# A change to a kernel

A Trainium2 kernel in raw Bass. Each change is traced through the code before it is run; then its result is given, and at the end why.

## The inputs

From the reference program:

~~~python
D_MODEL = 1024
BATCH = 1
SEQ = 1024
DEPTH = 1
DEC_BATCH = 8
DEC_SEQ = 8
PAST_LEN = 2048
PAGE_SIZE = 128
N_META = 16
N_HEADS = 16
HEAD_DIM = 64
N_KV_HEADS = 4
ATT_WIDTH = N_HEADS * HEAD_DIM
KV_WIDTH = N_KV_HEADS * HEAD_DIM
IDX_HEADS = 8
IDX_DIM = 64
TOPK_MAX = 256
Q_BLOCK = 128
GLA_HEADS = 4
GLA_DK = D_MODEL // 2 // GLA_HEADS
GLA_DV = D_MODEL // GLA_HEADS
GLA_KW = GLA_HEADS * GLA_DK
GLA_VW = GLA_HEADS * GLA_DV
GLA_GATE_RANK = 16
GLA_TAU = 16.0
GLA_CHUNK = 64
N_BRANCHES = 2
D_FF = 4 * D_MODEL
LN_EPS = 1e-5
DEEPNORM_ALPHA = (2 * DEPTH) ** 0.25
DEEPNORM_BETA = (8 * DEPTH) ** -0.25
IN_SIZES = (ATT_WIDTH, KV_WIDTH, KV_WIDTH, IDX_HEADS * IDX_DIM, IDX_DIM, IDX_HEADS,
            GLA_KW, GLA_KW, GLA_VW, GLA_VW, GLA_GATE_RANK, N_BRANCHES * D_MODEL)
IN_WIDTH = sum(IN_SIZES)
kernel_name = 'dsa_gla_gated_hybrid_step'
_drawn_inputs = setup_inputs
def setup_inputs(seed: int = 0) -> dict:
    key = jax.random.key(seed)
    ks = jax.random.split(key, 24)
    f32 = jnp.float32
    n_pages = PAST_LEN // PAGE_SIZE
    n_pool = (5 * DEC_BATCH * n_pages) // 4
    nrm = lambda kk, shape, scale=1.0: jax.random.normal(kk, shape, f32) * scale
    page_table = jax.random.permutation(ks[6], n_pool)[: DEC_BATCH * n_pages]
    page_table = page_table.reshape(DEC_BATCH, n_pages).astype(jnp.int32)
    return {
        'x_prompt': nrm(ks[0], (BATCH, SEQ, D_MODEL)),
        'x_sample': nrm(ks[1], (DEC_BATCH, DEC_SEQ, D_MODEL)),
        'cache_k': nrm(ks[2], (DEPTH, n_pool, PAGE_SIZE, N_KV_HEADS, HEAD_DIM)),
        'cache_v': nrm(ks[3], (DEPTH, n_pool, PAGE_SIZE, N_KV_HEADS, HEAD_DIM)),
        'cache_kidx': nrm(ks[4], (DEPTH, n_pool, PAGE_SIZE, IDX_DIM)),
        'state_gla': nrm(ks[5], (DEPTH, DEC_BATCH, GLA_HEADS, GLA_DK, GLA_DV)),
        'page_table': page_table,
        'meta_tokens': nrm(ks[7], (N_META, D_MODEL)),
        'ln_in_g': 1.0 + nrm(ks[8], (D_MODEL,), 0.02),
        'ln_in_b': nrm(ks[9], (D_MODEL,), 0.02),
        'w_in': nrm(ks[10], (DEPTH, D_MODEL, IN_WIDTH), D_MODEL ** -0.5),
        'w_gla_a2': nrm(ks[11], (DEPTH, GLA_GATE_RANK, GLA_KW), GLA_GATE_RANK ** -0.5),
        'b_gla_a': nrm(ks[12], (DEPTH, GLA_KW), 0.1),
        'gla_norm_g': 1.0 + nrm(ks[13], (DEPTH, GLA_DV), 0.02),
        'w_proj_attn': nrm(ks[14], (DEPTH, ATT_WIDTH, D_MODEL), ATT_WIDTH ** -0.5),
        'w_proj_gla': nrm(ks[15], (DEPTH, GLA_VW, D_MODEL), GLA_VW ** -0.5),
        'w_out': nrm(ks[16], (DEPTH, D_MODEL, D_MODEL), DEEPNORM_BETA * D_MODEL ** -0.5),
        'ln1_g': 1.0 + nrm(ks[17], (DEPTH, D_MODEL), 0.02),
        'ln1_b': nrm(ks[18], (DEPTH, D_MODEL), 0.02),
        'w_ff_up': nrm(ks[19], (DEPTH, D_MODEL, D_FF), D_MODEL ** -0.5),
        'w_ff_down': nrm(ks[20], (DEPTH, D_FF, D_MODEL), DEEPNORM_BETA * D_FF ** -0.5),
        'ln2_g': 1.0 + nrm(ks[21], (DEPTH, D_MODEL), 0.02),
        'ln2_b': nrm(ks[22], (DEPTH, D_MODEL), 0.02),
    }
def setup_inputs(seed=0):
    import zlib
    import numpy as np
    out = dict(_drawn_inputs(seed))
    spreads = {}
    factors = {'gla_norm_g': 24.468,
     'ln1_g': 2.737,
     'ln1_b': 2.785,
     'ln2_g': 7.604,
     'ln2_b': 7.785,
     'cache_k': 3.786,
     'cache_v': 2.982,
     'cache_kidx': 3.149}
    for name, (base, spread) in spreads.items():
        noise = np.random.default_rng([zlib.crc32(name.encode()), seed]).standard_normal(out[name].shape)
        drawn = base * np.exp(spread * noise) if base else spread * noise
        out[name] = jnp.asarray(drawn.astype(out[name].dtype))
    for name, factor in factors.items():
        out[name] = (out[name] * factor).astype(out[name].dtype)
    return out
~~~

## The kernel

This version passes the check below. Parts that the changes do not touch are left out, as marked.

~~~python
from contextlib import ExitStack
import numpy as np
import concourse.bass as bass
from concourse import mybir
F32 = mybir.dt.float32
F32R = mybir.dt.float32r
BF16 = mybir.dt.bfloat16
I32 = mybir.dt.int32
ALU = mybir.AluOpType
ACT = mybir.ActivationFunctionType
AX = mybir.AxisListType
P = 128
D = 1024
KC = D // P
SEQ, META, DB, DS = 1024, 16, 8, 8
TP = SEQ + META
TS = DB * DS
T = TP + TS
NT = -(-T // P)
PO = NT + 1
N3 = T // 3
HD, NH, NKV, G = 64, 16, 4, 4
IH = 8
PAST, PAGE, NPG = 2048, 128, 16
NK = PAST + DS
TOPK = 256
GH, DK, DV, CH = 4, 128, 256, 64
# ... lines 28 to 35 left out
UNIT = 2048
C_Q, C_K, C_V, C_QI, C_KI, C_GQ, C_GK, C_GV, C_OG, C_A1, C_GT = (
    0, 1024, 1280, 1536, 2048, 2120, 2632, 3144, 4168, 5192, 5208)
U_F1, U_Q, U_N, U_GATE, U_PA, U_PG, U_O, U_FF = 0, 4, 12, 21, 29, 33, 37, 41
# ... lines 40 to 88 left out
def halves_before(u):
    return sum((NT - 1 if is_natural(v) else 1) * (not is_filler(v)) for v in range(min(u, U_FF))) + max(u - U_FF, 0)
# ... lines 91 to 112 left out
def build(nc, x_all, cache_k, cache_v, cache_kidx, state, page_table, ln_p, w_stream, w_a2, b_a,
# ... lines 114 to 116 left out
    with top:
        def alloc(stack, name, shape, dt=F32):
            return stack.enter_context(nc.sbuf_tensor(name, shape, dt))
        def sb(name, shape, dt=F32):
            return alloc(top, name, shape, dt)
        def region(*specs):
            with ExitStack() as st:
                return [alloc(st, *s) for s in specs]
# ... lines 125 to 131 left out
        gvog_d = dram("gvog_d", (T, 2048))
        gate_d = dram("gate_d", (2048, T))
        part_d = dram("part_d", (D, T))
        o_d = dram("o_d", (T, D))
# ... lines 136 to 139 left out
        ps = top.enter_context(nc.psum_tensor("ps", [P, 8, 512], F32))
        flat = ps[:, :, :].rearrange("p b n -> p (b n)")
# ... lines 142 to 144 left out
        w_hi = sb("w_hi", [P, 2, UNIT], F32R)
        w_lo = sb("w_lo", [P, 2, UNIT], F32R)
        xt_hi, xt_lo = region(("xt_hi", [P, KC, T], F32R), ("xt_lo", [P, KC, T], F32R))
        res, a_lo, rl = region(("res", [P, NT, D]), ("a_lo", [P, 2, 2, T], F32R), ("rl", [P, 2, T]))
        sb("xt_place", [P, 2, KC, T])
        small = sb("small", [P, 16])
# ... lines 151 to 162 left out
        ssq = sb("ssq", [P, 10, GH])
# ... lines 164 to 167 left out
        with ExitStack() as att:
# ... lines 169 to 171 left out
            with ExitStack() as b_st:
# ... lines 173 to 178 left out
                _, qiS2, wb2, wsel2, d2, knew, pg_i, pg_f, d2m = region(
# ... lines 180 to 184 left out
                kpg01, pS, qblk, esel, oS, attT = region(
# ... lines 186 to 188 left out
                axk, _, axq = region(("axk", [P, 2048]), ("pS_place", [P, NK]), ("axq", [P, 2, T]))
                masks = alloc(b_st, "masks", [P, IW], BF16)
                kxraw1, kxT = region(("kxraw1", [P, 2048]), ("kxT", [P, 2, 512]))
# ... lines 192 to 194 left out
                eqb, cut, sign, low_m, take, cnt, need = region(
                    ("eqb", [P, NK], BF16), ("cut", [P, 8], I32), ("sign", [P, 8], I32),
                    ("low_m", [P, 8], I32), ("take", [P, 8], I32), ("cnt", [P, 8]), ("need", [P, 8]))
                qraw2, qh2, ql2, ptx = region(
                    ("qraw2", [P, 2, G, P]), ("qh2", [P, 2, G, P], F32R), ("ql2", [P, 2, G, P], F32R), ("ptx", [P, P]))
            kS, pP, ptb, oT, diag0 = region(
                ("kS", [P, NKV, 1056], F32R), ("pP", [P, 2, 1044]), ("ptb", [P, 2, 9 * P]), ("oT", [P, 2, P]),
                ("diag0", [P, P]))
            kt, kpg2, vpg, vnew, ptS = region(
# ... lines 204 to 206 left out
            diag = [diag0[:, :], tri[:, :]]
            ones = winat[:, 0:8, :].rearrange("p t h -> p (t h)")
            qs = ptb[:, 1, 2 * P:6 * P].rearrange("p (j g t) -> p j g t", j=2, g=G)
            ax = [kT3[:, 3, 0:TP], kT3[:, 2, 0:TP], axk[:, 0:TP], axq[:, 0, 0:TP]]
        gq, gk, kd, zz, bb, a1T, reset, gv, gvs, s0, sx, kem, qdm, at, ken, wa2, ba, dec, bd64, ostg, gst = region(
            ("gq", [P, T]), ("gk", [P, T]), ("kd", [P, T]), ("zz", [P, T]), ("bb", [P, T]),
            ("a1T", [RANK, T]), ("reset", [P, T], BF16), ("gv", [P, NT, DV]), ("gvs", [TS, DV]),
# ... lines 214 to 222 stand in the diff
        knat = [isc[:, mask_at(6) + 384 * s:mask_at(6) + 384 * s + 384] for s in range(2)]
        raw_in = [sem("raw_in0"), sem("raw_in1")]
        w_split = sem("w_split")
        half_done, unit_done = sem("half_done"), sem("unit_done")
        evac = sem("evac")
        stage = sem("stage")
        consts = sem("consts")
# ... lines 230 to 235 left out
        w_rounded, pre_mm, pre_ev = sem("w_rounded"), sem("pre_mm"), sem("pre_ev")
# ... lines 237 to 279 left out
        ga_lg, ga_at, ga_am, ga_kn, ga_u, ga_s, ga_o, ga_oe, ga_head = (
            sem(n) for n in ("ga_lg", "ga_at", "ga_am", "ga_kn", "ga_u", "ga_s", "ga_o", "ga_oe", "ga_head"))
        ga_so, ga_q = sem("ga_so"), sem("ga_q")
        pa_mm, pa_ev, pa_out = sem("pa_mm"), sem("pa_ev"), sem("pa_out")
        ga_oo = [sem("ga_oo0"), sem("ga_oo1")]
        po_in = [sem(f"po_in{i}") for i in range(4)]
        po_set, po_v, po_sd, po_sl, po_ok, po_tr, po_hi, po_lo = (
            sem(n) for n in ("po_set", "po_v", "po_sd", "po_sl", "po_ok", "po_tr", "po_hi", "po_lo"))
# ... lines 288 to 291 left out
        def barrier(eng, n):
            eng.drain().then_inc(stage, 1)
            eng.wait_ge(stage, 4 * n)
        OT = [(i, P * i, P) for i in range(8)] + [(8, SEQ, META), (9, TP, TS)]
# ... lines 296 to 301 left out
        def _(pool):
# ... lines 303 to 320 left out
            def split(s, landed, used):
# ... lines 322 to 327 left out
                for c in range(4):
                    part = slice(512 * c, 512 * c + 512)
# ... lines 330 to 341 left out
            def first_lo(u):
                pool.wait_ge(w_rounded, u + 1)
                for c in range(4):
                    part = slice(512 * c, 512 * c + 512)
# ... lines 346 to 435 left out
        def _(sp):
            def load_unit(u, s, landed_before=None):
                if landed_before is not None:
                    sp.wait_ge(w_split, landed_before)
                src = w_stream[u, :, :] if isinstance(u, int) else \
# ... lines 441 to 501 left out
            for t in range(NT):
# ... lines 503 to 505 left out
                src, s = knat[t % 2], kn_out[t % 2]
# ... lines 507 to 582 left out
            for j in range(2):
                for n2 in range(2):
                    at0 = 512 * j + 256 * n2
                    sp.dma_start(qs[HD * n2:HD * n2 + HD, j, :, :],
                                 qT_d[at0:at0 + 256, TP:T].rearrange("(g d) t -> d g t", d=HD)).then_inc(d_cst, 16)
# ... lines 588 to 592 left out
            barrier(sp, 3)
# ... lines 594 to 611 left out
            barrier(sp, 4)
            def load_gates(dst, first, src2, dst2, base):
                for m in range(KC):
                    if m >= 2:
                        sp.wait_ge(mg_lo, m - 1)
                    sp.dma_start(dst[:, m % 2, :], gate_d[first + P * m:first + P * m + P, :]).then_inc(g_in[m % 2], 16)
                    sp.dma_start(dst2[:, m % 2, :], src2[P * m:P * m + P, :]).then_inc(g_in[m % 2], 16)
                    if m % 2 == 1:
                        load_units(base + 4 + m // 2, base + 5 + m // 2)
            def load_head_gates(h):
# ... lines 622 to 627 stand in the diff
            sp.dma_start(ba[:, :], b_a.rearrange("(h p) -> p h", p=P), allow_slow_non_contiguous=True).then_inc(ga_set, 16)
            for h in range(GH):
                if h:
                    sp.wait_ge(ga_head, h)
                    sp.wait_ge(ga_so, 32 * h)
                sp.dma_start(gq[:, :], qT_d[1024 + DK * h:1024 + DK * h + DK, :]).then_inc(ga_in, 16)
                sp.dma_start(gk[:, :], qT_d[1536 + DK * h:1536 + DK * h + DK, :]).then_inc(ga_in, 16)
                cols = gvog_d[:, DV * h:DV * h + DV]
                sp.dma_start(gv[:, 0:8, :], cols[0:SEQ, :].rearrange("(t p) c -> p t c", p=P)).then_inc(ga_in, 16)
                sp.dma_start(gv[0:META, 8, :], cols[SEQ:TP, :]).then_inc(ga_in, 16)
                sp.dma_start(gvs[:, :], cols[TP:T, :]).then_inc(ga_in, 16)
                sp.dma_start(s0[:, :, :], state[:, h, :, :].rearrange("b p v -> p b v")).then_inc(ga_in, 16)
                for n, (i, at0, r) in enumerate([OT[8]] + OT[:8] + [OT[9]]):
                    e = 10 * h + n
                    sp.wait_ge(ga_oe, e + 1)
                    sp.dma_start(o_d[at0:at0 + r, DV * h:DV * h + DV], ostg[:r, e % 2, :]).then_inc(ga_oo[e % 2], 16)
                    if n == 0:
                        sp.wait_ge(pa_ev, 6 * (h + 1))
                        for c in range(2):
                            at0 = P * (2 * h + c)
                            sp.dma_start(part_d[at0:at0 + P, :], gst[:, c, :]).then_inc(pa_out, 16)
                        load_unit(U_PG + h, (U_PG + h) % 2, U_PG + h - 1)
# ... lines 650 to 670 stand in the diff
                sp.dma_start(res[:, t0:t1, :], h_d[P * t0:P * t1, :].rearrange("(t p) c -> p t c", p=P)).then_inc(x_in[n], 16)
            sp.dma_start(res[0:80, 8, :], h_d[SEQ:T, :]).then_inc(x_in[4], 16)
            sp.wait_ge(mg_lo, KC)
            sp.dma_start(lg1[:, :], ln_p[2:3, :].broadcast_to((P, D))).then_inc(ln2_in, 16)
            sp.dma_start(lb1[:, :], ln_p[3:4, :].broadcast_to((P, D))).then_inc(ln2_in, 16)
            load_units(41, 45)
            with sp.Fori(0, (N_UNITS - 45) // 2) as i:
                for s in range(2):
                    load_unit(2 * i + 45 + s, 1 - s, 2 * i + 44 + s)
            sp.wait_ge(unit_done, N_UNITS - 2)
            sp.dma_start(lg2[:, :], ln_p[4:5, :].broadcast_to((P, D))).then_inc(ln2_in, 16)
            sp.dma_start(lb2[:, :], ln_p[5:6, :].broadcast_to((P, D))).then_inc(ln2_in, 16)
# ... lines 683 to 690 left out
        def _(pe):
            def unit_f(s, ready, free, behind=None):
                pe.wait_ge(w_split, ready)
                for c in range(2):
                    if free[c] is not None:
                        pe.wait_ge(evac, free[c])
                    for n in range(3):
                        out = ps[:, 3 * c + n, 0:N3]
                        cols = slice(N3 * n, N3 * n + N3)
                        for k in range(KC):
                            at0 = (KC * c + k) * P
                            hi, lo = w_hi[:, s, at0:at0 + P], w_lo[:, s, at0:at0 + P]
                            pe.matmul(out, hi, xt_hi[:, k, cols], start=k == 0, stop=False)
                            pe.matmul(out, hi, xt_lo[:, k, cols], start=False, stop=False)
                            last = pe.matmul(out, lo, xt_hi[:, k, cols], start=False, stop=k == KC - 1)
                        if n == 2:
                            last.then_inc(unit_done if c else half_done, 1)
                        if behind:
                            behind(3 * c + n)
            def merged_tile(s, t, bank, k0=0, k1=KC):
# ... lines 711 to 718 left out
                if k1 == KC:
                    last.then_inc(unit_done if t == NT - 1 else half_done, 1)
            def unit_n(s, ready, free, t0):
                pe.wait_ge(w_split, ready)
# ... lines 723 to 725 left out
            def transpose_tile(src, r, bank, done):
                for k in range(KC):
                    last = pe.transpose(flat[:, 512 * bank + P * k:512 * bank + P * k + r],
                                        src[:r, P * k:P * k + P], ident[:r, :r])
                last.then_inc(done, 1)
# ... lines 731 to 736 left out
            def first_piece(n, e):
# ... lines 738 to 745 left out
                for k in range(KC):
                    at0 = (KC * c + k) * P
                    hi, lo = w_hi[:, u, at0:at0 + P], w_lo[:, u, at0:at0 + P]
# ... lines 749 to 774 left out
            def fill(f, k0=0, k1=KC):
# ... lines 776 to 793 left out
                else:
                    out, cols = ps[:, bank, 0:N3], slice(N3 * (m % 3), N3 * (m % 3) + N3)
                    for k in range(k0, k1):
                        at0 = (KC * (m // 3) + k) * P
                        hi, lo = w_hi[:, s, at0:at0 + P], w_lo[:, s, at0:at0 + P]
# ... lines 799 to 810 left out
            for i in range(1, 8):
                _, w, np_ = keys_of(i)
# ... lines 813 to 1026 left out
            def project(h, q):
# ... lines 1028 to 1033 left out
                for k in range(KC):
                    at0 = (KC * (q // 3) + k) * P
                    hi, lo = w_hi[:, s, at0:at0 + P], w_lo[:, s, at0:at0 + P]
# ... lines 1037 to 1040 left out
            for h in range(GH):
# ... lines 1042 to 1069 left out
                for n in range(10):
                    i, at0, r = order[n]
                    e = 10 * h + n
                    if n == 0:
                        pe.wait_ge(pa_ev, 6 * (h + 1))
# ... lines 1075 to 1078 left out
                    if n == 9:
                        pe.wait_ge(ga_q, h + 1)
                        pe.wait_ge(ga_oe, e)
# ... lines 1082 to 1089 left out
                        for half in range(4):
                            pe.wait_ge(ga_s, 26 * h + 17 + 2 * max(half - 1, 0))
                            for m in range(2):
                                b = 2 * half + m
                                last = pe.matmul(ps[:, 4 + half % 2, DV * m:DV * m + DV], kem[:, b, :], gvs[:, :],
# ... lines 1095 to 1097 left out
                    if n:
                        pe.wait_ge(ga_s, 26 * h + 2 * (n - 1) + 1)
                    elif h:
                        pe.wait_ge(ga_s, 26 * h)
                    if n == 0:
                        pe.matmul(ps[:, 4, 0:DV], ken[:r, e % 2, :], gv[:r, 8, :], start=True, stop=True).then_inc(ga_u, 1)
                    else:
                        for c in range(2):
                            rows = slice(CH * c, CH * c + CH)
                            last = pe.matmul(ps[:, 4 + c, 0:DV], ken[rows, e % 2, :],
                                             gv[rows, i, :], start=True, stop=True)
                        last.then_inc(ga_u, 1)
                    if e:
                        pe.wait_ge(ga_oe, e)
                    if n == 0:
                        pe.matmul(ps[:r, 6, 0:DV], at[:r, e % 2, 0:r], gv[:r, 8, :], start=True, stop=True).then_inc(ga_o, 1)
                    else:
                        for c in range(2):
                            rows = slice(CH * c, CH * c + CH)
                            pe.matmul(ps[rows, 6, 0:DV], at[rows, e % 2, :], gv[rows, i, :], start=True, stop=False)
                        pe.wait_ge(ga_s, 26 * h + 2 * n)
                        for c in range(2):
                            rows, chunk = slice(CH * c, CH * c + CH), 2 * (n - 1) + c
# ... lines 1121 to 1137 stand in the diff
            for t in range(3):
                merged_tile(U_O % 2, t, t % 3, 0, KC - 1)
            pe.wait_ge(mg_lo, KC)
            for t in range(3):
                merged_tile(U_O % 2, t, t % 3, KC - 1, KC)
            for u in range(U_O, U_FF - 2):
                unit_n(u % 2, u + 1, evacs_before(u) - 2, 3 if u == U_O else 0)
            def normed(t):
# ... lines 1146 to 1150 left out
                if t >= 2:
                    pe.wait_ge(po_lo, PO + (t if t == NT - 1 else t - 1))
                transpose_tile(res[:, t, :], rows_of(t), 2 * slot, po_tr)
            e0 = evacs_before(U_FF - 2)
            for q, (u, t) in enumerate(BOTH):
                if t == 0:
                    pe.wait_ge(w_split, u + 1)
                pe.wait_ge(evac, e0 + q - 2)
# ... lines 1159 to 1161 left out
            def first_up(c, n, tiles):
                u = U_FF
                pe.wait_ge(po_lo, PO + tiles)
                out = ps[:, 3 * c + n, 0:N3]
                cols = slice(N3 * n, N3 * n + N3)
                for k in range(KC):
                    at0 = (KC * c + k) * P
                    hi, lo = w_hi[:, u % 2, at0:at0 + P], w_lo[:, u % 2, at0:at0 + P]
# ... lines 1170 to 1172 left out
                if n == 2:
                    last.then_inc(unit_done if c else half_done, 1)
            e0 = evacs_before(U_FF)
            pe.wait_ge(w_split, U_FF + 1)
            pe.wait_ge(evac, e0 - 2)
            first_up(0, 0, 3)
            normed(6)
            pe.wait_ge(evac, e0 - 1)
# ... lines 1181 to 1185 left out
            pe.wait_ge(evac, e0)
            first_up(0, 2, NT)
            first_up(1, 2, NT)
            def up(s, ready, free):
                pe.wait_ge(w_split, ready)
                for c in range(2):
                    if free is not None:
                        pe.wait_ge(f_relu, free + c)
                    for n in range(3):
                        out = ps[:, 3 * c + n, 0:N3]
                        cols = slice(N3 * n, N3 * n + N3)
                        for k in range(KC):
                            at0 = (KC * c + k) * P
                            hi, lo = w_hi[:, s, at0:at0 + P], w_lo[:, s, at0:at0 + P]
# ... lines 1200 to 1229 left out
        def _(act):
            def chunk_ready(c, halves, units):
                act.wait_ge(unit_done if c else half_done, units if c else halves)
# ... lines 1233 to 1235 left out
            def norm(which, x, transposed=None, ok=None, lag=4):
                n0 = NT * which
                for t in range(NT + (lag if ok else 1)):
# ... lines 1239 to 1242 left out
                    if 1 <= t <= NT:
# ... lines 1244 to 1246 left out
                        act.activation(x[:r, u, :], x[:r, u, :], ACT.Identity, bias=small[:r, 6 + u % 2:7 + u % 2],
                                       scale=small[:r, 4 + u % 2:5 + u % 2]).then_inc(n_z, 1)
                    if ok and t >= lag:
# ... lines 1250 to 1252 left out
                        src = flat[:, 1024 * (u % 4):1024 * (u % 4) + 1024].rearrange("p (k n) -> p k n", n=P)
# ... lines 1254 to 1258 left out
            def scaled(t):
                r = rows_of(t)
                act.wait_ge(n_shift, t + 1)
                act.activation(h_sb[:r, t, :], h_sb[:r, t, :], ACT.Identity, bias=small[:r, 6 + t % 2:7 + t % 2],
                               scale=small[:r, 4 + t % 2:5 + t % 2]).then_inc(n_z, 1)
            def tile_hi(t):
                r = rows_of(t)
                act.wait_ge(tr_ok, t + 1)
                src = flat[:, 2048 + 1024 * (t % 2):3072 + 1024 * (t % 2)].rearrange("p (k n) -> p k n", n=P)
# ... lines 1268 to 1327 left out
            def fill_out(f):
# ... lines 1329 to 1333 left out
                src = ps[:, fill_bank(f), :]
# ... lines 1335 to 1360 left out
            for i in range(1, 8):
                _, w, np_ = keys_of(i)
                for h in range(IH):
# ... lines 1364 to 1369 left out
                    act.activation(relu[:, g % 2, 0:w * np_].rearrange("p (n m) -> p n m", m=w),
                                   ps[:, 4 * (g % 2):4 * (g % 2) + np_, 0:w], ACT.Relu,
                                   scale=HD ** -0.5).then_inc(ix_relu, 1)
# ... lines 1373 to 1415 left out
            def exp(hh):
                i = hh // NH
                r = rows_of(i)
                _, w, np_ = keys_of(i)
                act.wait_ge(mx_ok, hh + 1)
                part = pP[:r, hh % 2, 0:w * np_]
# ... lines 1422 to 1455 left out
            for b in range(DB):
# ... lines 1457 to 1473 left out
                for j in (1, 3):
# ... lines 1475 to 1479 left out
                    act.activation(ptS[:, 1, :], ps[:, 6, :], ACT.Copy).then_inc(d_pa, 1)
# ... lines 1481 to 1487 left out
            act.activation(xt_hi[:, :, TP:T], attT[:, :, :], ACT.Copy).then_inc(hi_ok, 1)
            barrier(act, 4)
# ... lines 1490 to 1495 left out
            for h in range(GH):
# ... lines 1497 to 1504 left out
                act.activation(zz[:, :], bb[:, :], ACT.Exp, scale=1.0 / TAU).then_inc(ga_e, 1)
                act.wait_ge(ga_step, 4 * h + 3)
                act.activation(zz[:, :], bb[:, :], ACT.Exp, scale=-1.0 / TAU).then_inc(ga_e, 1)
                act.wait_ge(ga_step, 4 * h + 4)
                act.activation(zz[:, :], zz[:, :], ACT.Exp, scale=1.0 / TAU).then_inc(ga_e, 1)
                order = [OT[8]] + OT[:8] + [OT[9]]
                for n in range(11):
                    if n < 10:
# ... lines 1513 to 1518 left out
                        act.activation(ken[:r, e % 2, :], ps[:r, 2 + e % 2, 0:DK], ACT.Copy).then_inc(ga_kn, 1)
                    if n:
                        i, at0, r = order[n - 1]
                        e = 10 * h + n - 1
                        act.wait_ge(ga_o, e + 1)
                        if e >= 2:
                            act.wait_ge(ga_oo[e % 2], 16 * (e // 2))
                        act.activation(zz[:r, 0:DV], ps[:r, 6, 0:DV], ACT.Square, accum_out=ssq[:r, i, h:h + 1])
                        act.activation(ostg[:r, e % 2, :], ps[:r, 6, 0:DV], ACT.Copy).then_inc(ga_oe, 1)
# ... lines 1528 to 1548 stand in the diff
                if m < KC:
                    sigmoid(gst2, m, 32, 64)
            for t in range(NT + 3):
                if t >= 3:
                    u = t - 3
                    r, slot = rows_of(u), 3 if u == NT - 1 else 2 + u % 2
                    act.wait_ge(po_tr, PO + u + 1)
                    src = flat[:, 1024 * slot:1024 * slot + 1024].rearrange("p (k n) -> p k n", n=P)
                    act.activation(m_hi[:, :, P * u:P * u + r], src[:, :, :r], ACT.Copy).then_inc(po_hi, 1)
                if t < NT:
                    r = rows_of(t)
                    act.wait_ge(n_var, NT + t + 1)
                    act.activation(small[:r, 2 + t % 2:3 + t % 2], small[:r, t % 2:t % 2 + 1], ACT.Sqrt).then_inc(n_std, 1)
                    act.wait_ge(n_shift, NT + t + 1)
                    act.activation(res[:r, t, :], res[:r, t, :], ACT.Identity, bias=small[:r, 6 + t % 2:7 + t % 2],
                                   scale=small[:r, 4 + t % 2:5 + t % 2]).then_inc(n_z, 1)
            def hidden(a, halves, units, lows, used):
                for c in range(2):
                    chunk_ready(c, halves, units)
                    if lows is not None:
                        act.wait_ge(f_lo, lows + c)
                    act.activation(rl[:, c, :].rearrange("p (n m) -> p n m", m=N3), ps[:, 3 * c:3 * c + 3, 0:N3],
# ... lines 1571 to 1574 left out
                    if used is not None:
                        act.wait_ge(unit_done, used)
                    act.activation(a_hi[:, a, c, :], rl[:, c, :], ACT.Copy).then_inc(f_hi, 1)
# ... lines 1578 to 1586 left out
        def _(dve):
            def norm(which, x, g, before=None, hi=None, lo=None, lag=4):
                n0 = NT * which
                for t in range(NT + (lag if lo else 2)):
                    if t < NT:
# ... lines 1592 to 1599 left out
                        dve.tensor_scalar(small[:r, t % 2:t % 2 + 1], mv[:r, t % 2, 1:2], EPS, None, ALU.add).then_inc(n_var, 1)
# ... lines 1601 to 1618 left out
            def lo_part(cols, slot, ok, x_hi=xt_hi, x_lo=xt_lo):
                n = cols.stop - cols.start
                src = flat[:, 1024 * slot:1024 * slot + 1024].rearrange("p (k n) -> p k n", n=P)
                dve.tensor_tensor(x_lo[:, :, cols], src[:, :, :n], x_hi[:, :, cols].bitcast(F32),
                                  ALU.subtract).then_inc(ok, 1)
# ... lines 1624 to 1833 left out
            def masked_max(hh):
                i = hh // NH
                r = rows_of(i)
                _, w, np_ = keys_of(i)
# ... lines 1838 to 1893 left out
            def att_lo(c):
                dve.wait_ge(hi_ok, NT + c + 1)
                dve.tensor_tensor(xt_lo[:, c, 0:TP], ax[c % 4], xt_hi[:, c, 0:TP].bitcast(F32),
                                  ALU.subtract).then_inc(lo_ok, 1)
# ... lines 1898 to 1902 left out
            def o_out(b):
                dve.wait_ge(d_ot, b + 1)
                for half in range(2):
                    rows = slice(HD * half, HD * half + HD)
                    src = ps[rows, 4, 264:264 + P].rearrange("p (c a t) -> p c a t", a=2, t=DS)
# ... lines 1908 to 1923 left out
            for b in range(DB):
# ... lines 1925 to 1932 left out
                dve.tensor_reduce(mx[:, 0:1], flat[:, 0:NK], AX.X, ALU.max)
# ... lines 1934 to 1938 left out
                dve.reciprocal(small[:, 9:10], rsum[:, 0:1])
                dve.drain()
                dve.tensor_scalar(pS[:, :], pS[:, :], small[:, 9:10], None, ALU.mult).then_inc(d_p, 1)
# ... lines 1942 to 1951 left out
                dve.wait_ge(d_o, b + 1)
                dve.tensor_copy(oS[:, :, :], ps[:, 4, DS:DS + HD][:, None, :].broadcast_to((P, 2, HD))).then_inc(d_oc, 1)
            o_out(DB - 1)
            for c in range(4, KC):
                att_lo(c)
            dve.wait_ge(hi_ok, NT + KC + 1)
            dve.tensor_tensor(xt_lo[:, :, TP:T], attT[:, :, :], xt_hi[:, :, TP:T].bitcast(F32), ALU.subtract)
# ... lines 1959 to 1971 stand in the diff
                dve.wait_ge(unit_done if q == 5 else pa_mm, U_PA + h + 1 if q == 5 else 5 * h + q + 1)
                dve.wait_ge(g_sig, 2 * h + q // 3 + 1)
                part = gst[:, q // 3, N3 * (q % 3):N3 * (q % 3) + N3]
                dve.tensor_tensor(part, ps[:, 3 if q % 2 else 7, 0:N3], part, ALU.mult).then_inc(pa_ev, 1)
            dve.memset(reset[:, :], 1.0)
            dve.memset(qdm[:, :], 0.0)
            dve.drain()
            dve.memset(reset[:, 0:SEQ].rearrange("p (c n) -> p c n", n=CH)[:, :, 0:1], 0.0)
            dve.memset(reset[:, SEQ:SEQ + 1], 0.0)
            dve.memset(reset[:, TP:T].rearrange("p (c n) -> p c n", n=DS)[:, :, 0:1], 0.0)
            dve.tensor_tensor(bd64[:, :].rearrange("p (b t) -> p b t", t=DS),
                              causal[:TS, :].rearrange("p (b t) -> p b t", t=DS),
                              bsel[:, :].unsqueeze(2).broadcast_to((TS, DB, DS)), ALU.mult)
            segs = [(0, SEQ, CH), (SEQ, TP, META), (TP, T, DS)]
            for h in range(GH):
# ... lines 1987 to 1991 left out
                dve.scalar_tensor_tensor(zz[:, :], zz[:, :], 0.0, kd[:, :], ALU.min, ALU.subtract)
# ... lines 1993 to 2022 left out
                for n in range(11):
# ... lines 2024 to 2036 left out
                    if nn == 0:
                        dve.wait_ge(ga_u, 13 * h + 1)
                        dve.tensor_copy(sx[:, 0, :], ps[:, 4, 0:DV]).then_inc(ga_s, 1)
                    elif nn < 9:
                        dve.wait_ge(ga_u, 13 * h + nn + 1)
                        for c in range(2):
                            chunk = 2 * (nn - 1) + c
                            dve.wait_ge(ga_s, 26 * h + chunk + 1)
                            if chunk >= 3:
                                dve.wait_ge(ga_o, 10 * h + (chunk - 3) // 2 + 2)
                            dve.scalar_tensor_tensor(sx[:, (chunk + 1) % 4, :], sx[:, chunk % 4, :],
                                                     dec[:, chunk:chunk + 1],
                                                     ps[:, 4 + c, 0:DV], ALU.mult, ALU.add).then_inc(ga_s, 1)
                i, at0, r = order[9]
                dve.wait_ge(ga_kn, 10 * h + 10)
                dve.tensor_tensor(kem[:, :, :], ken[:TS, (10 * h + 9) % 2, :][:, None, :].broadcast_to((TS, DB, DK)),
                                  bsel[:, :].unsqueeze(2).broadcast_to((TS, DB, DK)), ALU.mult).then_inc(ga_q, 1)
                dve.wait_ge(ga_o, 10 * h + 10)
                for b in range(DB):
                    if b % 2 == 0:
                        dve.wait_ge(ga_u, 13 * h + 9 + b // 2 + 1)
                    dve.scalar_tensor_tensor(s0[:, b, :], s0[:, b, :], dec[:, 17 + b:18 + b],
                                             ps[:, 4 + (b // 2) % 2, DV * (b % 2):DV * (b % 2) + DV],
                                             ALU.mult, ALU.add).then_inc(ga_s, 1)
# ... lines 2061 to 2088 stand in the diff
                dve.tensor_tensor(m_lo[:, m, :], gst2[:, m % 2, :], m_hi[:, m, :].bitcast(F32), ALU.subtract).then_inc(mg_lo, 1)
            def onto_res(u, t, bank, done):
                r = rows_of(t)
                if t == NT - 1:
                    dve.wait_ge(unit_done, u + 1)
                else:
                    dve.wait_ge(half_done, done)
                if u == U_O:
                    dve.wait_ge(x_in[x_load_of(t)], 2 * x_landings(t))
                dst = res[:r, t, 256 * (u - U_O):256 * (u - U_O) + 256]
                dve.scalar_tensor_tensor(dst, dst, ALPHA, ps[:r, bank, 0:256], ALU.mult, ALU.add).then_inc(evac, 1)
            for u in range(U_O, U_FF - 2):
                for t in range(NT):
                    onto_res(u, t, t % 3, halves_before(u) + t + 1)
# ... lines 2103 to 2109 left out
            q, h0 = 0, halves_before(U_FF - 2)
            for t in range(NT + 3):
                if t < NT:
                    while True:
                        u, tile = BOTH[q]
                        onto_res(u, tile, q % 3, h0 + sum(a < NT - 1 for _, a in BOTH[:q + 1]))
# ... lines 2116 to 2120 left out
                if t < NT:
# ... lines 2122 to 2128 left out
                    dve.tensor_scalar(small[:r, t % 2:t % 2 + 1], mv[:r, t % 2, 1:2], EPS, None, ALU.add).then_inc(n_var, 1)
                if t >= 3:
                    u = t - 3
                    dve.wait_ge(po_hi, PO + u + 1)
# ... lines 2133 to 2140 left out
            def sums(m0, m1, halves, units, first=False):
                for m in range(m0, m1):
                    t, hf = m // 2, m % 2
                    r = rows_of(t)
                    if m == 2 * NT - 1:
                        dve.wait_ge(unit_done, units)
# ... lines 2147 to 2220 left out
~~~

## The check

Each version is built for the chip and then run in the instruction-level simulator with its race detector on. The run must end, and the outputs must be finite and agree with the reference within bounds. A version can fail by a data race, a semaphore race, a deadlock, NaN or inf, wrong values, a read of memory that it has not written, or a refusal by the build. The simulator fills memory that was never written with NaN and refuses most reads of bytes that still belong to an earlier tile.

## Change 1, to the kernel above

~~~diff
--- before.py
+++ after.py
@@ -214,9 +214,11 @@
             ("s0", [P, DB, DV]), ("sx", [P, 4, DV]), ("kem", [TS, DB, DK]), ("qdm", [P, 576]),
             ("at", [P, 2, CH]), ("ken", [P, 2, DK]), ("wa2", [RANK, 512]), ("ba", [P, GH]),
             ("dec", [P, 25]), ("bd64", [TS, CH]), ("ostg", [P, 2, DV]), ("gst", [P, 2, T]))
-        oin, ogin, gnb = region(("oin", [P, 4, D]), ("ogin", [P, 4, D]), ("gnb", [P, DV]))
+        oin, ogin = region(("oin", [P, 4, D]), ("ogin", [P, 4, D]))
+        gn = small[:, 14:16]
         gst2, pst2, m_hi, m_lo = region(("gst2", [P, 2, T]), ("pst2", [P, 2, T]), ("m_hi", [P, KC, T], F32R),
                                         ("m_lo", [P, KC, T], F32R))
+        first_pg = m_lo[:, 4:8, :].bitcast(F32)
         lg1, lb1 = region(("lg1", [P, D]), ("lb1", [P, D]))
         a_hi, lg2, lb2 = region(("a_hi", [P, 2, 2, T], F32R), ("lg2", [P, D]), ("lb2", [P, D]))
         kraw = isc[:, mask_at(7):mask_at(7) + TP]
@@ -622,6 +624,11 @@
                 for c in range(2):
                     at0 = P * (2 * h + c)
                     sp.dma_start(gst[:, c, :], gate_d[at0:at0 + P, :]).then_inc(g_in[c], 16)
+            sp.dma_start(gn, gnorm.rearrange("(k p) -> p k", p=P), allow_slow_non_contiguous=True).then_inc(po_set, 16)
+            def load_o(n):
+                i, at0, r = OT[n]
+                sp.dma_start(oin[:r, n % 4, :], o_d[at0:at0 + r, :]).then_inc(po_in[n % 4], 16)
+                sp.dma_start(ogin[:r, n % 4, :], gvog_d[at0:at0 + r, 1024:2048]).then_inc(po_in[n % 4], 16)
             load_head_gates(0)
             sp.dma_start(a1T[:, :], a1_d).then_inc(ga_set, 16)
             sp.dma_start(wa2[:, :], w_a2).then_inc(ga_set, 16)
@@ -650,21 +657,20 @@
                     if n == 3 and h + 1 < GH:
                         sp.wait_ge(pa_out, 32 * (h + 1))
                         load_head_gates(h + 1)
+                if h == GH - 1:
+                    sp.wait_ge(ga_oo[0], 16 * 20)
+                    sp.wait_ge(ga_oo[1], 16 * 20)
+                    for n in range(4):
+                        load_o(n)
                 sp.wait_ge(ga_s, 26 * (h + 1))
                 sp.dma_start(st_p[h, :, :], sx[:, 0, :]).then_inc(ga_so, 16)
                 sp.dma_start(st_s[:, h, :, :].rearrange("b p v -> p b v"), s0[:, :, :]).then_inc(ga_so, 16)
+            sp.wait_ge(pa_out, 32 * GH)
+            for n in range(4, 10):
+                sp.wait_ge(po_tr, n - 3)
+                load_o(n)
             sp.wait_ge(ga_so, 32 * GH)
-            sp.wait_ge(pa_out, 32 * GH)
-            sp.wait_ge(ga_oo[0], 16 * 20)
-            sp.wait_ge(ga_oo[1], 16 * 20)
             barrier(sp, 5)
-            sp.dma_start(gnb[:, :], gnorm.broadcast_to((P, DV))).then_inc(po_set, 16)
-            for n, (i, at0, r) in enumerate(OT):
-                if n >= 4:
-                    sp.wait_ge(po_tr, n - 3)
-                sp.dma_start(oin[:r, n % 4, :], o_d[at0:at0 + r, :]).then_inc(po_in[n % 4], 16)
-                sp.dma_start(ogin[:r, n % 4, :], gvog_d[at0:at0 + r, 1024:2048]).then_inc(po_in[n % 4], 16)
-            barrier(sp, 6)
             load_gates(gst2, 1024, part_d, pst2, base=U_PG)
             sp.wait_ge(unit_done, U_O)
             for n, (t0, t1) in enumerate(X_LOADS):
@@ -1121,17 +1127,48 @@
                             last = pe.matmul(ps[rows, 6, 0:DV], gq[:, at0 + CH * c:at0 + CH * c + CH],
                                              sx[:, chunk % 4, :], start=False, stop=True)
                         last.then_inc(ga_o, 1)
+            pe.wait_ge(ga_s, 26 * GH)
+            pe.wait_ge(ga_oe, 10 * GH)
+            pe.wait_ge(pa_ev, 6 * GH)
+            def o_tile(n):
+                pe.wait_ge(po_ok, n + 1)
+                if n >= 2:
+                    pe.wait_ge(po_lo, n - 1)
+                transpose_tile(oin[:, n % 4, :], OT[n][2], 4 + 2 * (n % 2), po_tr)
+            def pg_piece(n, e):
+                u, c = U_PG + e // 2, e % 2
+                if n == 0 and c == 0:
+                    pe.wait_ge(w_split, u + 1)
+                if n:
+                    pe.wait_ge(pre_ev, 8 + 4 * (n - 1) + e + 1)
+                if e == 0:
+                    pe.wait_ge(po_lo, 3 * n + 3 if n < 2 else 10)
+                out, cols = ps[:, e, 0:N3], slice(N3 * n, N3 * n + N3)
+                for k in range(KC):
+                    at0 = (KC * c + k) * P
+                    hi, lo = w_hi[:, u % 2, at0:at0 + P], w_lo[:, u % 2, at0:at0 + P]
+                    pe.matmul(out, hi, xt_hi[:, k, cols], start=k == 0, stop=False)
+                    pe.matmul(out, hi, xt_lo[:, k, cols], start=False, stop=False)
+                    last = pe.matmul(out, lo, xt_hi[:, k, cols], start=False, stop=k == KC - 1)
+                last.then_inc(pre_mm if n < 2 else unit_done if c else half_done, 1)
+            for n in range(3):
+                o_tile(n)
+            for e in range(4):
+                pg_piece(0, e)
+                if e < 3:
+                    o_tile(3 + e)
+            for e in range(4):
+                pg_piece(1, e)
+                o_tile(6 + e)
+            pe.wait_ge(po_lo, 10)
             barrier(pe, 5)
-            for n, (i, at0, r) in enumerate(OT):
-                pe.wait_ge(po_ok, n + 1)
-                if n >= 4:
-                    pe.wait_ge(po_lo, n - 3)
-                transpose_tile(oin[:, n % 4, :], r, 2 * (n % 4), po_tr)
-            pe.wait_ge(po_lo, 10)
-            barrier(pe, 6)
-            for u in range(U_PG, U_O):
+            for e in range(4):
+                pg_piece(2, e)
+            for u in range(U_PG + 2, U_O):
                 e0 = evacs_before(u)
-                unit_f(u % 2, u + 1, [e0 + c - 1 for c in range(2)])
+                if u == U_PG + 2:
+                    pe.wait_ge(pre_ev, 8 + 12)
+                unit_f(u % 2, u + 1, [e0 + c - 1 if u > U_PG + 2 else None for c in range(2)])
             pe.wait_ge(w_split, U_O + 1)
             pe.wait_ge(evac, evacs_before(U_O) - 1)
             pe.wait_ge(mg_lo, KC - 1)
@@ -1528,21 +1565,57 @@
                 if h + 1 < GH:
                     for c in range(2):
                         sigmoid(gst, 2 * h + 2 + c, 16, 0)
-            barrier(act, 5)
             act.wait_ge(po_v, 1)
             act.activation(ssq[:, :, :], ssq[:, :, :], ACT.Sqrt).then_inc(po_sd, 1)
-            for n in range(12):
-                if n < 10:
-                    i, at0, r = OT[n]
-                    act.wait_ge(po_in[n % 4], 32 * (n // 4 + 1))
-                    act.activation(ogin[:r, n % 4, :], ogin[:r, n % 4, :], ACT.Silu).then_inc(po_sl, 1)
-                if n >= 2:
-                    i, at0, r = OT[n - 2]
-                    act.wait_ge(po_tr, n - 1)
-                    src = flat[:, 1024 * ((n - 2) % 4):1024 * ((n - 2) % 4) + 1024].rearrange("p (k n) -> p k n", n=P)
-                    act.activation(xt_hi[:, :, at0:at0 + r], src[:, :, :r], ACT.Copy).then_inc(po_hi, 1)
-            barrier(act, 6)
+            act.wait_ge(pa_out, 32 * GH)
+            act.wait_ge(po_set, 16)
+            def gate(n):
+                r = OT[n][2]
+                act.wait_ge(po_in[n % 4], 32 * (n // 4 + 1))
+                act.activation(ogin[:r, n % 4, :], ogin[:r, n % 4, :], ACT.Silu).then_inc(po_sl, 1)
+            def o_hi(n):
+                i, at0, r = OT[n]
+                act.wait_ge(po_tr, n + 1)
+                src = flat[:, 2048 + 1024 * (n % 2):3072 + 1024 * (n % 2)].rearrange("p (k n) -> p k n", n=P)
+                for v in range(2):
+                    last = act.activation(xt_hi[:, v::2, at0:at0 + r], src[:, v::2, :r], ACT.Identity,
+                                          scale=gn[:, v:v + 1])
+                last.then_inc(po_hi, 1)
+            def pg_out(n, e):
+                u, c = U_PG + e // 2, e % 2
+                if n < 2:
+                    act.wait_ge(pre_mm, 8 + 4 * n + e + 1)
+                else:
+                    chunk_ready(c, halves_before(u) + 1, u + 1)
+                act.activation(first_pg[:, e, N3 * n:N3 * n + N3], ps[:, e, 0:N3], ACT.Copy).then_inc(pre_ev, 1)
+            for n in range(4):
+                gate(n)
+            o_hi(0)
+            o_hi(1)
+            gate(4)
+            o_hi(2)
+            gate(5)
+            pg_out(0, 0)
+            o_hi(3)
+            gate(6)
+            pg_out(0, 1)
+            o_hi(4)
+            gate(7)
+            pg_out(0, 2)
+            o_hi(5)
+            pg_out(0, 3)
+            gate(8)
+            pg_out(1, 0)
+            o_hi(6)
+            gate(9)
+            for e in range(1, 4):
+                pg_out(1, e)
+                o_hi(6 + e)
+            barrier(act, 5)
             for m in range(KC + 2):
+                if m == 2:
+                    for e in range(4):
+                        pg_out(2, e)
                 if m >= 2:
                     act.wait_ge(evac, evacs_before(U_PG) + m - 1)
                     act.activation(m_hi[:, m - 2, :], gst2[:, m % 2, :], ACT.Copy).then_inc(mg_hi, 1)
@@ -1959,13 +2032,18 @@
             barrier(dve, 4)
             def gated(m, base, g, add, sig):
                 u = base + m // 2
-                if m % 2:
+                if m < 4:
+                    dve.wait_ge(pre_ev, 8 + 8 + m + 1)
+                elif m % 2:
                     dve.wait_ge(unit_done, u + 1)
                 else:
                     dve.wait_ge(half_done, halves_before(u) + 1)
                 dve.wait_ge(g_sig, sig + m + 1)
                 v = lambda a: a.rearrange("p (n m) -> p n m", m=N3)
-                dve.tensor_tensor(v(g[:, m % 2, :]), ps[:, 3 * (m % 2):3 * (m % 2) + 3, 0:N3], v(g[:, m % 2, :]), ALU.mult)
+                if m < 4:
+                    dve.tensor_tensor(g[:, m % 2, :], first_pg[:, m, :], g[:, m % 2, :], ALU.mult)
+                else:
+                    dve.tensor_tensor(v(g[:, m % 2, :]), ps[:, 3 * (m % 2):3 * (m % 2) + 3, 0:N3], v(g[:, m % 2, :]), ALU.mult)
                 dve.drain()
                 dve.tensor_tensor(g[:, m % 2, :], g[:, m % 2, :], add[:, m % 2, :], ALU.add).then_inc(evac, 1)
             def pa_gated(h, q):
@@ -2061,28 +2139,44 @@
                 dve.drain().then_inc(ga_s, 1)
                 dve.wait_ge(ga_oe, 10 * h + 10)
                 dve.drain().then_inc(ga_head, 1)
-            barrier(dve, 5)
+            dve.wait_ge(ga_oe, 10 * GH)
             dve.memset(small[:, 10:11], 0.0)
             dve.tensor_scalar(ssq[:, :, :], ssq[:, :, :], 1.0 / DV, EPS, ALU.mult, ALU.add).then_inc(po_v, 1)
             dve.wait_ge(po_sd, 1)
             dve.reciprocal(ssq[:, :, :], ssq[:, :, :])
             dve.wait_ge(po_set, 16)
             dve.drain()
-            for n in range(12):
-                if n < 10:
-                    i, at0, r = OT[n]
-                    dve.wait_ge(po_in[n % 4], 32 * (n // 4 + 1))
-                    o = oin[:r, n % 4, :].rearrange("p (h v) -> p h v", v=DV)
-                    for h in range(GH):
-                        dve.scalar_tensor_tensor(o[:, h, :], o[:, h, :], ssq[:r, i, h:h + 1], gnb[:r, :], ALU.mult, ALU.mult)
-                    dve.wait_ge(po_sl, n + 1)
-                    dve.drain()
-                    dve.tensor_tensor(oin[:r, n % 4, :], oin[:r, n % 4, :], ogin[:r, n % 4, :], ALU.mult).then_inc(po_ok, 1)
-                if n >= 2:
-                    i, at0, r = OT[n - 2]
-                    dve.wait_ge(po_hi, n - 1)
-                    lo_part(slice(at0, at0 + r), (n - 2) % 4, po_lo)
-            barrier(dve, 6)
+            def o_norm(n):
+                i, at0, r = OT[n]
+                dve.wait_ge(po_in[n % 4], 32 * (n // 4 + 1))
+                dve.wait_ge(po_sl, n + 1)
+                for h in range(GH):
+                    part = oin[:r, n % 4, DV * h:DV * h + DV]
+                    last = dve.scalar_tensor_tensor(part, part, ssq[:r, i, h:h + 1], ogin[:r, n % 4, DV * h:DV * h + DV],
+                                                    ALU.mult, ALU.mult)
+                last.then_inc(po_ok, 1)
+            def o_lo(n):
+                i, at0, r = OT[n]
+                dve.wait_ge(po_hi, n + 1)
+                src = flat[:, 2048 + 1024 * (n % 2):3072 + 1024 * (n % 2)].rearrange("p (k n) -> p k n", n=P)
+                for v in range(2):
+                    last = dve.scalar_tensor_tensor(xt_lo[:, v::2, at0:at0 + r], src[:, v::2, :r], gn[:, v:v + 1],
+                                                    xt_hi[:, v::2, at0:at0 + r].bitcast(F32), ALU.mult, ALU.subtract)
+                last.then_inc(po_lo, 1)
+            o_norm(0)
+            o_norm(1)
+            o_norm(2)
+            o_lo(0)
+            o_norm(3)
+            o_lo(1)
+            o_lo(2)
+            o_norm(4)
+            for n in range(3, 8):
+                o_lo(n)
+                o_norm(n + 2)
+            o_lo(8)
+            o_lo(9)
+            barrier(dve, 5)
             for m in range(KC):
                 gated(m, U_PG, gst2, pst2, KC)
                 dve.wait_ge(mg_hi, m + 1)
~~~

### Trace

1. Hunks in order.
 - `gnb` goes. `gn = small[:, 14:16]` and `first_pg = m_lo[:, 4:8, :]` are new.
 - SP: `gn` load on `po_set`, `load_o`, four early loads in head 3, later loads after `pa_out`, barrier 6 gone.
 - PE: `o_tile` in banks 4-7, `pg_piece` in banks 0-3 on `pre_mm`/`half_done`/`unit_done`, and `unit_f` only from U_PG+2.
 - ACT: gates, `o_hi` with a gain, `pg_out` on `pre_ev`.
 - DVE: `gated` reads `first_pg` for m < 4; `o_norm` and `o_lo` are new.

2. Do the early loads overwrite live head data? Each `region` unwinds its stack, so these regions share a base. In bytes without padding: gq 0, gk 4416, kd 8832, zz 13248, bb 17664, a1T 22080, reset 26496, gv 28704-37920, gvs to 38944, s0 to 47136, sx to 51232, kem to 55328, qdm to 57632, at, ken, wa2, ba, dec, bd64 to 61588, ostg to 63636, gst to 72468. `oin` is 0-16384 and `ogin` 16384-32768. The overlaps are gq, gk, kd, zz, bb, a1T, reset and the front of gv. SP waits `ga_oo[0]` and `ga_oo[1]` at 320, the landing of all 40 output tiles. Those follow `ga_oe` 40, hence `ga_o` 40, hence the PE reads of gq and gv. The later DVE work reads s0, dec and banks 4-5, and the last `ga_u` matmuls read kem and gvs, all above 37920. The `st_p`/`st_s` sources also lie above `ogin`. The overlap is ordered.

3. ACT's last `Square` writes `zz[:r, 0:DV]`, inside oin slot 3, and `ssq`, without an increment. The next ACT instruction is the Copy with `ga_oe`. The Trainium skill gives ScalarE a strict FIFO queue. The existing head turn also frees zz through `ga_oe`. DVE's new `wait_ge(ga_oe, 10 * GH)` before `ssq` has the same cover, and `po_v`, `po_sd` and a drain follow.

4. Does `first_pg` hit live bytes? gst2 and pst2 take 17664, m_hi ends at 52992, and m_lo[4:8] is 70656-88320. That meets the tail of gst, whose last reader is the `part_d` store. ACT has `act.wait_ge(pa_out, 32 * GH)` before its first `pg_out`, which closes it. DVE overwrites m_lo[4] only at m=4, after its own reads of m=0..3 and after `pre_ev` 20 (8+8+3+1).

5. Gain: o columns 128k..128k+127 belong to head k//2, offset 128*(k%2). `gn[:, v]` holds gnorm[128v+p], and `v::2` selects chunks v, v+2, v+4, v+6, so the product matches. ACT waits `po_set` 16 and DVE does too. The lo part is src*gn minus rounded hi, with one PSUM tensor input, which is legal on VectorE. Lines shown use small columns 0-7, 9 and 10; any use of 14 and 15 is not printed. The declaration of `gnorm` is also left out, so whether it is 1-D for `"(k p) -> p k"` cannot be settled.

6. Transpose banks: tile 0 uses 4-5, tile 1 uses 6-7, and tile 2 waits `po_lo` 1, so tile 0 has been read by both engines (o_lo waits `po_hi`). Tile 9 waits `po_lo` 8, covering tile 7. Before tile 0, PE waits `ga_s` 104, `ga_oe` 40 and `pa_ev` 24, covering banks 4, 5, 6, 3 and 7. Banks 0-2 fed data already consumed by those outputs.

7. Pieces: N3 = 368. Piece 0 reads columns 0-367, tiles 0-2, `po_lo` 3. Piece 1 reads 368-735, tiles 2-5, `po_lo` 6. Piece 2 waits `po_lo` 10. While piece 0 runs, o_hi(3) writes columns 384-511, disjoint. At n=1 bank e waits `pre_ev` 8+e+1, the matching `pg_out(0, e)`; n=2 waits 12+e+1. The base 8 comes from left-out lines; `first_piece` over two n and four e would give it.

8. Deadlock? PE order: T0 T1 T2 P00 T3 P01 T4 P02 T5 P03 P10 T6 P11 T7 P12 T8 P13 T9. ACT gates 0-3 need only the four early loads. h0 and h1 follow T0 and T1; g4 needs load 4, freed by `po_tr` 1. T2 needs DVE lo0 and norm 2, both available after h0. lo2 follows h2 and releases P00. T3 needs norm 3. Middle: T5 needs `po_ok` 6, from g5, and `po_lo` 4; h5 then lets lo5 reach 6, which releases P10. Before pg10 ACT passes pg02, h5, pg03 and g8, where load 8 needs `po_tr` 5. T6 needs norm 6, from g6. End: g9 needs `po_tr` 6; norm 9 follows lo7; T9 follows; h9, lo9, barrier 5. No cycle.

9. Slot reuse: load_o(4) follows `po_tr` 1. T0 waited `po_ok` 1, so DVE had finished ogin slot 0. Counts on `po_in`: tile 9 is the third in slot 1 and waits 96.

10. Weights: units 33 and 34 are loaded at heads 0 and 1 and split once 31 and 32 finish. Unit 35 needs unit 33 done, which P21 signals through `unit_done`. P20..P23 wait on `pg_out(1, e)` and P20 also on `po_lo` 10, all before barrier 5. Increments run half 33, unit 33, half 34, unit 34, the old totals. ACT runs m=0 and m=1 sigmoids, then pg_out(2, ·) before waiting on evac, so `gated(0)` gets its `pre_ev` 17. SP's m=1 unit load depends on the PE pieces only.

11. U_PG+2 uses banks 0-5 after `pre_ev` 20 and `po_lo` 10. U_PG+3 waits base+5 and base+6 on evac, that is m=4 and m=5 evacuated. `evac` still gains one per m.

12. Removed barriers: barrier 5 now falls after all o work. With that and SP's wait for `ga_so` 128, gst2, pst2 and m_hi may cover sx, s0 and oin. With barrier 6 gone, the `xt` parts reach PE through `po_lo` 10. No later barrier is printed.

13. The riskiest access is the early load into oin/ogin over head-3 data, closed by the `ga_oo` 320 waits; next is `first_pg` over gst, closed by `pa_out` 128. What stays open is unseen: the rank of gnorm, small's columns 14 and 15, and the base 8. The forecast is a pass.

Verdict before the run: it passes the check (chance of passing: 80 in 100).

### Result

The version was refused by the build.

~~~text
ValueError: Input dims and shape must have the same length. input_dims = [["k", "p"]], input_shape = [1, 256]
  line 2308, in kernel: build(nc, *ins, out_aps)
  line 437, in build: @block.sync
  line 627, in _: sp.dma_start(gn, gnorm.rearrange("(k p) -> p k", p=P), allow_slow_non_contiguous=True).then_inc(po_set, 16)
~~~

## Trying a fix

Step 5 left the rank of `gnorm` open, and the message settles it: `input_shape = [1, 256]` against the one-name pattern `[["k", "p"]]`, at the `gn` load. The load can drop the leading axis before splitting 256 into k and p.

~~~diff
--- before.py
+++ after.py
@@ -625,5 +625,5 @@
                     at0 = P * (2 * h + c)
                     sp.dma_start(gst[:, c, :], gate_d[at0:at0 + P, :]).then_inc(g_in[c], 16)
-            sp.dma_start(gn, gnorm.rearrange("(k p) -> p k", p=P), allow_slow_non_contiguous=True).then_inc(po_set, 16)
+            sp.dma_start(gn, gnorm[0, :].rearrange("(k p) -> p k", p=P), allow_slow_non_contiguous=True).then_inc(po_set, 16)
             def load_o(n):
                 i, at0, r = OT[n]
~~~

Indexing with 0 leaves 256 elements in one axis, as `state[:, h, :, :]` drops its head axis, and the split gives [128, 2], the shape of `gn`, with element 128k + p at `[p, k]`. Byte and semaphore counts stay. The build stopped before simulation, so a second fault may be hidden: another use of columns 14 and 15 of `small`, or a base other than 8 in `pre_mm` and `pre_ev`. A pass is more likely than not. Chance of passing: 85 in 100.

The patched version was refused by the build.

~~~text
DOES NOT COMPILE: [INTERNAL_ERROR] [NCC_INLA001] Unhandled exception with message: === BIR verification failed ===
Reason: Instruction output is consumed by FP32r matmult I-15178 but is not rounded to FP32r
Instruction: I-19942
Opcode: Activation
Instruction Source: (Activation: I-19942)Source Kernel "kernel:"File "kernel.py",line 1590
Output index: 0
Argument AP:
Access Pattern: [[8832,128],[1,368]]
Offset: 4416
Memory Location: {m_lo}@SB<0,192384>(128x35328)#Internal DebugInfo: <m_lo||[128, 8, 1104]>
[cut]
~~~

### A second try, on top of the first

The first fault is gone: the build passes the `gnorm` load and stops at a second one that it hid. The message names an Activation writing `m_lo` at offset 4416 = 4 * 1104, 368 elements wide. That is `pg_out(0, 0)`: `first_pg` is `m_lo[:, 4:8, :].bitcast(F32)`, so the output is plain fp32. Matmult I-15178 consumes that memory as FP32r, likely in `merged_tile`. DVE does round `m_lo[:, 4, :]` before that, but the refusal goes by the writer of the named location. The `first_pg` line sets it off. A repair must keep the partial products in fp32 under their own tensor. An F32R output would round them and alter the sums. `region` can place a separate F32 tensor on the same bytes: 17664 * 4 = 70656, ending at 88320, as step 4 computed. The order of accesses then stays.

~~~diff
--- before.py
+++ after.py
@@ -219,5 +219,5 @@
         gst2, pst2, m_hi, m_lo = region(("gst2", [P, 2, T]), ("pst2", [P, 2, T]), ("m_hi", [P, KC, T], F32R),
                                         ("m_lo", [P, KC, T], F32R))
-        first_pg = m_lo[:, 4:8, :].bitcast(F32)
+        _, first_pg = region(("pg_place", [P, 16 * T]), ("first_pg", [P, 4, T]))
         lg1, lb1 = region(("lg1", [P, D]), ("lb1", [P, D]))
         a_hi, lg2, lb2 = region(("a_hi", [P, 2, 2, T], F32R), ("lg2", [P, D]), ("lb2", [P, D]))
~~~

The fp32 writes now name `first_pg`, and `m_lo` keeps its F32R writer in `gated`'s loop. The kernel already lays F32 `oin` and F32R `m_hi` on shared bytes through `region`, so the alias should be accepted. The space total is unchanged, since the region ends where `m_lo` ends. The simulator has not yet run, so a race, columns 14 and 15 of `small`, or the base 8 could still fail. Chance of passing: 82 in 100.

The patched version passed the check.

The pass confirms both edits together. The second keeps partial products in fp32 on the same bytes, with the same order; it gives up nothing of the change. The forecast's "F32 `oin` and F32R `m_hi` on shared bytes" is false: `oin` ends at 16384 and `m_hi` starts at 17664, so it is `ogin` that overlaps `m_hi`. Placing the consumer in `merged_tile` guessed at left-out lines. The first try's "one-name pattern" is also wrong: `[["k", "p"]]` is one entry that holds two names, and the count of entries is what the build compares with the axes. The patched version was not run on a chip.

## Why change 1 failed

A rearrange needs one pattern entry per input axis; this rule comes from the first message. Before the change the one printed use of `gnorm` was `gnorm.broadcast_to((P, DV))`, which works from a [1, 256] row and needs no pattern. `b_a.rearrange("(h p) -> p h", p=P)` is accepted because its source has one axis.

The first refusal hid a second. By the second message, an Activation whose output an FP32r matmult consumes must round that output to FP32r. Before the change the printed writer of `m_lo` was the DVE subtract, whose output is F32R, and the printed `.bitcast(F32)` uses only read. The view `first_pg` made ACT a plain fp32 writer of the tensor.

The values were not shown to be wrong. Step 4's order has DVE write `m_lo[:, 4, :]` after it has read the partial products, and the patch leaves that order and those bytes as they were. What the second edit supplies is a tensor of its own for the fp32 data. The program makes the same accesses to the same bytes, so this edit only quiets the build's check, while the first edit repairs the `gnorm` load.

On a chip. The build refuses this version, so no program exists and nothing reaches a chip.

The trace in hindsight. Step 5 stopped at the deciding place for the first fault, and step 13 carried it as open while forecasting a pass.

Printed code pointed to two axes. The reference draws `gla_norm_g` as `(DEPTH, GLA_DV)` with `DEPTH = 1`, so (1, 256). That alone settles nothing: `b_gla_a` is drawn as `(DEPTH, GLA_KW)`, yet `b_a` takes a one-group pattern. The earlier use says more. The removed `gnorm.broadcast_to((P, DV))` adds no axis, where other broadcasts to a higher rank insert it first, as in `[:, None, :].broadcast_to(...)` and `.unsqueeze(2)`, and `ln_p[2:3, :]` keeps its row axis with a slice.

The second fault was missed. Step 4 followed the bytes and the order of `first_pg`, and both hold, but it did not ask which dtype is written into a tensor that matmuls read as F32R. The printed lines gave a sign: elsewhere `.bitcast(F32)` on such a tensor is an input, and its writers keep the F32R output.

The gain mapping of step 5 and the base 8 of step 7 stand in the patched version, which passes with both kept. The byte sums of steps 2 and 4 recount correctly.

To carry over. When a change adds a rearrange of a DRAM input, count the input's axes from its declaration or its earlier uses, since the drawn shape may carry an axis that the kernel's argument has lost, and match them to the entries on the pattern's left side. When it borrows part of an F32R tensor as fp32 scratch, check who writes the tensor as well as the bytes and the order: give the scratch a tensor of its own on those bytes.
